# Attention value products gathered into one run per head pair, with new homes for the transposed probability tiles of the third part

A Trainium2 kernel in Tile, reviewed for correctness before it was run.

## The reference

~~~python
import math
import jax, jax.numpy as jnp
from jax import lax
import numpy as np
D_MODEL = 2048
BATCH = 1
SEQ = 512
DEPTH = 1
HEAD_DIM = 64
A_HEADS = 16
A_KV_HEADS = 2
WINDOW = 128
BLOCK = 128
B_HEADS = 16
KV_RANK = 256
IDX_HEADS = 16
IDX_DIM = 64
TOPK_MAX = 256
NUM_BUCKETS = 32
MAX_DISTANCE = 128
D_FF = 5632
CONV_WIDTH = 3
EPS = 1e-6
NEG_INF = -1e30
IDX_SCALE = IDX_DIM ** -0.5 * IDX_HEADS ** -0.5
MIX_WIDTH = (A_HEADS + B_HEADS) * HEAD_DIM
A_Q = A_HEADS * HEAD_DIM
A_KV = A_KV_HEADS * HEAD_DIM
B_Q = B_HEADS * HEAD_DIM
I_Q = IDX_HEADS * IDX_DIM
IN_WIDTH = A_Q + 2 * A_KV + B_Q + KV_RANK + I_Q + IDX_DIM + IDX_HEADS
SPLIT_POINTS = (
    A_Q,
    A_Q + A_KV,
    A_Q + 2 * A_KV,
    A_Q + 2 * A_KV + B_Q,
    A_Q + 2 * A_KV + B_Q + KV_RANK,
    A_Q + 2 * A_KV + B_Q + KV_RANK + I_Q,
    A_Q + 2 * A_KV + B_Q + KV_RANK + I_Q + IDX_DIM,
)
kernel_name = "hymba_swa_dsa_convffn_adaln"
def rms_norm(x, g):
    xf = x.astype(jnp.float32)
    y = xf * lax.rsqrt(jnp.mean(xf * xf, axis=-1, keepdims=True) + EPS)
    return (y * g.astype(jnp.float32)).astype(x.dtype)
def rel_bucket(dist):
    n = jnp.maximum(dist, 0)
    max_exact = NUM_BUCKETS // 2
    nf = jnp.maximum(n, 1).astype(jnp.float32)
    large = max_exact + (jnp.log(nf / max_exact) / math.log(MAX_DISTANCE / max_exact)
                         * (NUM_BUCKETS - max_exact)).astype(jnp.int32)
    large = jnp.minimum(large, NUM_BUCKETS - 1)
    return jnp.where(n < max_exact, n, large)
def swa_attention(q, k, v, sinks, rel_table):
    Bsz, T, H, D = q.shape
    nblk = T // BLOCK
    G = H // A_KV_HEADS
    qb = q.reshape(Bsz, nblk, BLOCK, A_KV_HEADS, G, D)
    pad = ((0, 0), (BLOCK, 0), (0, 0), (0, 0))
    kp = jnp.pad(k, pad).reshape(Bsz, nblk + 1, BLOCK, A_KV_HEADS, D)
    vp = jnp.pad(v, pad).reshape(Bsz, nblk + 1, BLOCK, A_KV_HEADS, D)
    kb = jnp.concatenate([kp[:, :-1], kp[:, 1:]], axis=2)
    vb = jnp.concatenate([vp[:, :-1], vp[:, 1:]], axis=2)
    s = jnp.einsum('bnqkgd,bnskd->bnkgqs', qb, kb).astype(jnp.float32) * (D ** -0.5)
    i = jnp.arange(BLOCK, dtype=jnp.int32)[:, None]
    j = jnp.arange(2 * BLOCK, dtype=jnp.int32)[None, :]
    dist = i + BLOCK - j
    in_window = (dist >= 0) & (dist < WINDOW)
    key_pos = jnp.arange(nblk, dtype=jnp.int32)[:, None, None] * BLOCK - BLOCK + j[None]
    valid = in_window[None] & (key_pos >= 0)
    bias = jnp.transpose(rel_table[rel_bucket(dist)], (2, 0, 1))
    bias = bias.reshape(A_KV_HEADS, G, BLOCK, 2 * BLOCK).astype(jnp.float32)
    s = jnp.where(valid[None, :, None, None], s + bias[None, None], NEG_INF)
    sink = sinks.astype(jnp.float32).reshape(A_KV_HEADS, G)[None, None, :, :, None, None]
    m = jnp.maximum(jnp.max(s, axis=-1, keepdims=True), sink)
    e = jnp.exp(s - m)
    p = e / (jnp.sum(e, axis=-1, keepdims=True) + jnp.exp(sink - m))
    o = jnp.einsum('bnkgqs,bnskd->bnqkgd', p.astype(v.dtype), vb)
    return o.reshape(Bsz, T, H * D)
def dsa_attention(q, c_kv, w_uk, w_uv, q_idx, k_idx, w_idx, rel_table):
    Bsz, T, H, D = q.shape
    nblk = T // BLOCK
    topk = min(TOPK_MAX, T // 4)
    scale = D ** -0.5
    key_pos = jnp.arange(T, dtype=jnp.int32)
    def one_block(blk):
        start = blk * BLOCK
        qpos = start + jnp.arange(BLOCK, dtype=jnp.int32)
        qi = lax.dynamic_slice_in_dim(q_idx, start, BLOCK, axis=1)
        wi = lax.dynamic_slice_in_dim(w_idx, start, BLOCK, axis=1)
        qb = lax.dynamic_slice_in_dim(q, start, BLOCK, axis=1)
        dots = jnp.einsum('bqhd,bsd->bqhs', qi, k_idx).astype(jnp.float32)
        index_score = jnp.einsum('bqh,bqhs->bqs', wi.astype(jnp.float32),
                                 jax.nn.relu(dots)) * IDX_SCALE
        causal = key_pos[None, :] <= qpos[:, None]
        index_score = jnp.where(causal[None], index_score, NEG_INF)
        _, sel = lax.top_k(index_score, topk)
        c_sel = jax.vmap(lambda ck, ix: ck[ix])(c_kv, sel)
        q_lat = jnp.einsum('bqhd,hrd->bqhr', qb, w_uk)
        s = jnp.einsum('bqhr,bqkr->bqhk', q_lat, c_sel).astype(jnp.float32) * scale
        dist = qpos[None, :, None] - sel
        bias = jnp.moveaxis(rel_table[rel_bucket(dist)], -1, 2).astype(jnp.float32)
        s = jnp.where((dist >= 0)[:, :, None, :], s + bias, NEG_INF)
        p = jax.nn.softmax(s, axis=-1).astype(c_sel.dtype)
        o_lat = jnp.einsum('bqhk,bqkr->bqhr', p, c_sel)
        o = jnp.einsum('bqhr,hrd->bqhd', o_lat, w_uv)
        return o.reshape(Bsz, BLOCK, H * D)
    out = lax.map(one_block, jnp.arange(nblk, dtype=jnp.int32))
    return jnp.transpose(out, (1, 0, 2, 3)).reshape(Bsz, T, H * D)
def conv_ffn(h, w_up, conv_w, conv_b, w_down):
    u, g = jnp.split(h @ w_up, 2, axis=-1)
    u = lax.conv_general_dilated(
        u, conv_w[:, None, :], window_strides=(1,), padding=((CONV_WIDTH - 1, 0),),
        dimension_numbers=('NWC', 'WIO', 'NWC'), feature_group_count=D_FF) + conv_b
    return (jax.nn.silu(u) * g) @ w_down
def setup_inputs(seed: int = 0) -> dict:
    key = jax.random.key(seed)
    ks = jax.random.split(key, 20)
    f32 = jnp.float32
    nrm = lambda k, shape, s: jax.random.normal(k, shape, f32) * s
    return {
        "x": nrm(ks[0], (BATCH, SEQ, D_MODEL), 1.0),
        "c": nrm(ks[1], (BATCH, D_MODEL), 1.0),
        "w_mod": nrm(ks[2], (DEPTH, D_MODEL, 6 * D_MODEL), D_MODEL ** -0.5),
        "b_mod": nrm(ks[3], (DEPTH, 6 * D_MODEL), 0.02),
        "norm_attn": 1.0 + nrm(ks[4], (DEPTH, D_MODEL), 0.02),
        "w_in": nrm(ks[5], (DEPTH, D_MODEL, IN_WIDTH), D_MODEL ** -0.5),
        "attn_sinks": nrm(ks[6], (DEPTH, A_HEADS), 0.5),
        "kv_norm": 1.0 + nrm(ks[7], (DEPTH, KV_RANK), 0.02),
        "w_uk": nrm(ks[8], (DEPTH, B_HEADS, KV_RANK, HEAD_DIM), KV_RANK ** -0.5),
        "w_uv": nrm(ks[9], (DEPTH, B_HEADS, KV_RANK, HEAD_DIM), KV_RANK ** -0.5),
        "rel_bias": nrm(ks[10], (NUM_BUCKETS, A_HEADS + B_HEADS), 0.3),
        "w_out": nrm(ks[11], (DEPTH, MIX_WIDTH, D_MODEL), MIX_WIDTH ** -0.5),
        "norm_ffn": 1.0 + nrm(ks[12], (DEPTH, D_MODEL), 0.02),
        "w_up": nrm(ks[13], (DEPTH, D_MODEL, 2 * D_FF), D_MODEL ** -0.5),
        "conv_w": nrm(ks[14], (DEPTH, CONV_WIDTH, D_FF), CONV_WIDTH ** -0.5),
        "conv_b": nrm(ks[15], (DEPTH, D_FF), 0.02),
        "w_down": nrm(ks[16], (DEPTH, D_FF, D_MODEL), D_FF ** -0.5),
        "norm_final": 1.0 + nrm(ks[17], (D_MODEL,), 0.02),
    }
def reference(x, c, w_mod, b_mod, norm_attn, w_in, attn_sinks, kv_norm, w_uk, w_uv,
              rel_bias, w_out, norm_ffn, w_up, conv_w, conv_b, w_down, norm_final):
    Bsz, T, _ = x.shape
    rel_a = rel_bias[:, :A_HEADS]
    rel_b = rel_bias[:, A_HEADS:]
    c_act = jax.nn.silu(c)
    for l in range(DEPTH):
        mod = c_act @ w_mod[l] + b_mod[l]
        sh1, sc1, g1, sh2, sc2, g2 = [m[:, None, :] for m in jnp.split(mod, 6, axis=-1)]
        h = rms_norm(x, norm_attn[l]) * (1.0 + sc1) + sh1
        qa, ka, va, qb, ckv, qi, ki, wi = jnp.split(h @ w_in[l], SPLIT_POINTS, axis=-1)
        qa = qa.reshape(Bsz, T, A_HEADS, HEAD_DIM)
        ka = ka.reshape(Bsz, T, A_KV_HEADS, HEAD_DIM)
        va = va.reshape(Bsz, T, A_KV_HEADS, HEAD_DIM)
        qb = qb.reshape(Bsz, T, B_HEADS, HEAD_DIM)
        ckv = rms_norm(ckv, kv_norm[l])
        qi = qi.reshape(Bsz, T, IDX_HEADS, IDX_DIM)
        out_a = swa_attention(qa, ka, va, attn_sinks[l], rel_a)
        out_b = dsa_attention(qb, ckv, w_uk[l], w_uv[l], qi, ki, wi, rel_b)
        mix = jnp.concatenate([out_a, out_b], axis=-1) @ w_out[l]
        x = x + g1 * mix
        h = rms_norm(x, norm_ffn[l]) * (1.0 + sc2) + sh2
        x = x + g2 * conv_ffn(h, w_up[l], conv_w[l], conv_b[l], w_down[l])
    return rms_norm(x, norm_final)
_drawn_inputs = setup_inputs
def setup_inputs(seed=0):
    import zlib
    import numpy as np
    out = dict(_drawn_inputs(seed))
    spreads = {}
    factors = {'norm_attn': 5.738,
     'attn_sinks': 38.955,
     'kv_norm': 8.0,
     'norm_ffn': 4.123,
     'conv_b': 6.907,
     'norm_final': 8.224}
    for name, (base, spread) in spreads.items():
        noise = np.random.default_rng([zlib.crc32(name.encode()), seed]).standard_normal(out[name].shape)
        drawn = base * np.exp(spread * noise) if base else spread * noise
        out[name] = __import__('jax').numpy.asarray(drawn.astype(out[name].dtype))
    for name, factor in factors.items():
        out[name] = (out[name] * factor).astype(out[name].dtype)
    return out
~~~

## The kernel before

This version passed the check below.

Parts that the change does not touch are left out, as marked.

~~~python
from contextlib import ExitStack, contextmanager
import concourse.bass as bass
import concourse.tile as tile
from concourse import mybir
from concourse.masks import make_identity
from concourse._compat import with_exitstack
F32 = mybir.dt.float32
F32R = mybir.dt.float32r
AF = mybir.ActivationFunctionType
OP = mybir.AluOpType
PSUM = bass.MemoryType.PSUM
DRAM = bass.MemoryType.DRAM
P = 128
T = 512
D = 2048
KT = D // P
NB = T // P
FF = 5632
FT = FF // P
HEADS = 16
NEG = 1e30
EPS = 1e-6
TOPK = 128
KEYW = 4 * P + 80
AHEAD_LOAD = 5
RAW, PAIRS = 5, 3
AHEAD_SPLIT = 3
@with_exitstack
def hybrid_trunk(ctx, tc, xT, cT, wm, bm, nrm, wik, wiq, wi1, sinks, kvn, wuk, wuv, rel, onehot,
                 wo, wup, cw, cb, wdn, out):
    nc = tc.nc
    act, dve, pe, pool, sp = nc.scalar, nc.vector, nc.tensor, nc.gpsimd, nc.sync
    class Counted:
        def __init__(self, to):
# ... lines 35 to 44 left out
        def transpose(self, out, x, eye):
            self.count(out, x)
            return self.to.transpose(out, x, eye)
    pe = Counted(pe)
    const = ctx.enter_context(tc.tile_pool(name="const", bufs=1))
    ringc = tc.tile_pool(name="ring", bufs=1, side="right")
    ring = ringc.__enter__()
    big = ctx.enter_context(tc.tile_pool(name="big", bufs=1))
    class Pieces:
        def __init__(self, tiles):
            self.t, self.n = tiles, KT // len(tiles)
        def __getitem__(self, key):
            return self.t[key[1] // self.n][:, key[1] % self.n]
    def whole(name):
        return [Pieces([big.tile([P, 4, T], F32R, tag=f"b{'hl'[i]}{j}", name=f"{name}{'hl'[i]}{j}")
                        for j in range(4)]) for i in range(2)]
    h1h, h1l = whole("h1")
    psp = ctx.enter_context(tc.tile_pool(name="psum", bufs=1, space=PSUM))
    banks = {"acc": 2, "sc": 3, "tp": 2, "o": 1}
    sc_turn = [0]
    def bank(tag, name, shape=(P, T)):
# ... lines 66 to 68 left out
        return psp.tile(list(shape), F32, tag=tag, bufs=banks.get(tag, 1), name=name)
# ... lines 70 to 76 left out
    dram = ctx.enter_context(tc.tile_pool(name="scratch", bufs=1, space=DRAM))
    identr = const.tile([P, P], F32R, name="identr")
    ones = const.tile([P, P], F32, name="ones")
# ... lines 80 to 83 left out
    epsc = const.tile([P, 9], F32, name="epsc")[:, 0:1]
    pool.memset(epsc, EPS)
    def load_const(ap, shape, name):
        t = const.tile(shape, F32, name=name)
        pool.dma_start(t, ap)
        return t
    first = {n: (const.tile(shape, F32, name=n), ap) for n, ap, shape in (
        ("c_sb", cT, [P, KT]), ("sink_sb", sinks, [P, HEADS]), ("bm_sb", bm, [P, 24, 4]),
        ("nrm_sb", nrm, [P, 3, KT]))}
    c_sb, sink_sb, bm_sb, nrm_sb = [t for t, _ in first.values()]
    rel_sb = const.tile([33, 32], F32, name="rel_sb")
    pool.memset(rel_sb[32:33], -NEG)
    pool.dma_start(rel_sb[0:32], rel)
    ixc = tc.tile_pool(name="ix", bufs=1)
    ix = ixc.__enter__()
    qi = [ix.tile([P, T], F32, tag=f"m{i}", name=f"qi{i}") for i in range(8)]
    cact = c_sb
    cpad = ix.tile([P, KT, 32], F32, name="cpad")
    pool.memset(cpad, 0.0)
    onepad = const.tile([P, 32], F32, name="onepad")
    pool.memset(onepad, 0.0)
    pool.memset(onepad[:, 0:1], 1.0)
    mod = const.tile([P, 24, 4], F32, name="mod")
    a1 = const.tile([P, KT], F32, name="a1")
    a2 = const.tile([P, KT], F32, name="a2")
# ... lines 109 to 116 left out
    nsink = const.tile([P, HEADS], F32, name="nsink")
    mixd = [dram.tile([P, T], F32, name=f"mixd{i}") for i in range(KT)]
    biasd = dram.tile([32, 2, 1024], F32, name="biasd")
# ... lines 120 to 123 left out
    def pair_tile(name):
        return ring.tile([P, 2, 512], F32, tag="two", bufs=PAIRS, name=name)
    def load_raw(src, name):
        t = ring.tile([P, 512], F32, tag="raw", bufs=RAW, name=name)
# ... lines 128 to 130 left out
    def split(raw, lo, n, name):
        hi_t = ring.tile([P, 512], F32R, tag="whi", bufs=4, name=f"{name}h")
        lo_t = ring.tile([P, 512], F32R, tag="wlo", bufs=4, name=f"{name}l")
# ... lines 134 to 136 left out
    def mm3(ps, wh, wl, ah, al, start, stop):
        pe.matmul(ps, wh, ah, start=start, stop=False)
        pe.matmul(ps, wh, al, start=False, stop=False)
        pe.matmul(ps, wl, ah, start=False, stop=stop)
    def keep_busy(n, name, src):
        ps = bank("o", name)
        for i in range(n):
            pe.matmul(ps[:, :P], ones, src[:, :P], start=True, stop=True)
    def rstd_of(*a, **k):
        return list(rstd_parts(*a, **k))[1]
    def rstd_parts(accs, n, name, get, diag, nb=NB, busy=0):
        ps = get(f"{name}s")
        for b in range(nb):
            for i, a in enumerate(accs):
                pe.matmul(ps[:, b:b + 1], a[:, P * b:P * b + P], ones[:, 0:1],
                          start=i == 0, stop=i == len(accs) - 1)
        if busy:
            keep_busy(busy, f"{name}b", accs[0])
        r = const.tile([P, NB], F32, tag="rms", bufs=1, name=f"{name}r")
# ... lines 156 to 161 left out
        for b in range(nb):
            pe.matmul(out[:, P * b:P * b + P], ones, diag[:, P * b:P * b + P], start=True, stop=True)
        yield out
    def modulate(hi_t, lo_t, xk, a, b):
# ... lines 166 to 173 left out
    def mod_load(g, q, mp, bufs):
        t = mp.tile([P, 4, 512], F32, tag="mraw", bufs=bufs, name=f"mraw{g}_{q}")
        sp.dma_start(t, wm[g, q])
        return t
    def mod_acc(accs, t, kt):
        acc = accs[kt % len(accs)]
        if kt < len(accs):
            tc.keep_in_program_order(dve.tensor_scalar(acc, t, cact[:, kt:kt + 1], None, OP.mult))
        else:
            tc.keep_in_program_order(dve.scalar_tensor_tensor(acc, t, cact[:, kt:kt + 1], acc, OP.mult, OP.add))
    def mod_rows(ps, t, q, start, stop):
        for k in range(4):
            pe.matmul(ps[32 * k:32 * k + 32], cpad[:, 4 * q + k], t[:, k], start=start, stop=stop)
    def mod_cols(ps, accs):
        for i in range(4):
            for a in accs:
                pe.matmul(ps[:, i:i + 1], a[:, P * i:P * i + P], ones[:, 0:1],
                          start=a is accs[0], stop=a is accs[-1])
    def mod_accs(g, mp, bufs, n=1):
        return [mp.tile([P, 512], F32, tag=f"macc{i}", bufs=1 if i else bufs, name=f"macc{g}_{i}") for i in range(n)]
# ... lines 194 to 204 left out
    def mod_gen(groups, load, depth, mp, get, behind=0, bufs=1):
# ... lines 206 to 208 left out
        def columns(g, acc):
            ps = get(f"mps{g}")
            mod_cols(ps, acc)
            return lambda: tc.keep_in_program_order(
                dve.tensor_tensor(mod[:, g], ps[:, 0:4], bm_sb[:, g], OP.add))
        for i, (g, kt) in enumerate(pieces):
            if due and i > due[0][0]:
                if bufs == 1:
                    yield
                middle.append(columns(*due.pop(0)[1:]))
            if i + depth - 1 < len(pieces):
                tiles.append(load(*pieces[i + depth - 1]))
            if kt == 0:
                acc = mod_accs(g, mp, bufs)
            mod_acc(acc, tiles.pop(0), kt)
            if kt == KT - 1:
                due.append((i + behind, g, acc))
            yield
        for _ in range(behind):
# ... lines 228 to 231 left out
    active, idle = [], []
    middle = []
    def start(gen, delay=0, low=False):
        def run():
            for _ in range(delay):
                yield
            yield from gen
        (idle if low else active).append(run())
    paced = []
    def pace(gen, every):
        paced.append([gen, every, pe.cols])
    def run_paced(all_of=False):
        for e in list(paced):
            while all_of or pe.cols >= e[2]:
                e[2] += e[1]
                if next(e[0], StopIteration) is StopIteration:
                    paced.remove(e)
                    break
    def run_middle():
        todo = list(middle)
        middle.clear()
        for f in todo:
            f()
# ... lines 255 to 261 left out
    def finish_all():
        run_paced(True)
        while active or idle or middle:
            step()
    class Raw:
# ... lines 267 to 281 left out
    def unit_slots(src, name, ps_of, acts, after):
        raw = Raw(src, f"{name}r")
        box = {}
        def mm(s):
# ... lines 286 to 293 left out
            return f
        return [Slot(raw, s, mm(s), (lambda: after(box["ps"])) if s == 3 else None) for s in range(4)]
    def drive(slots, lo, hi, halves=False, ahead=AHEAD_LOAD):
        for i in range(lo, hi):
            for j in range(i, min(i + ahead + 1, len(slots))):
                slots[j].load()
            for j in range(i, min(i + min(ahead, AHEAD_SPLIT) + 1, len(slots))):
                slots[j].split()
            if halves:
# ... lines 303 to 313 left out
    with tc.tile_pool(name="ph0", bufs=1) as p0:
        xn = [p0.tile([P, 4, T], F32, name=f"xn{i}") for i in range(4)]
        ORD = (["c_sb"],["sink_sb"],["bm_sb","nrm_sb"])
# ... lines 317 to 320 left out
        def fetch_keys(j):
            t = p0.tile([P, 2, KEYW], F32, tag="kraw", bufs=2, name=f"wik{j}")
# ... lines 323 to 334 left out
        def fill(n):
            for _ in range(n):
# ... lines 337 to 351 left out
                accs = maccs[j]
                if k < len(accs):
                    dve.tensor_scalar(accs[k], fetched[j, q][:, kt % 4], cact[:, kt:kt + 1], None, OP.mult)
                else:
                    acc = accs[k % len(accs)]
                    dve.scalar_tensor_tensor(acc, fetched[j, q][:, kt % 4], cact[:, kt:kt + 1], acc, OP.mult, OP.add)
        fill.at = 0
        cps, kws = {}, {}
        def split0(j):
# ... lines 361 to 363 left out
            wkh = p0.tile([P, 2, 80], F32R, tag="wkh", bufs=2, name=f"wkh{j}")
            wkl = p0.tile([P, 2, 80], F32R, tag="wkl", bufs=2, name=f"wkl{j}")
# ... lines 366 to 368 left out
        for n in ORD[0]:
            sp.dma_start(*first[n])
        sp.dma_start(xn[1], xT[1])
        for n in ORD[1]:
            sp.dma_start(*first[n])
        for i in range(2, 4):
            sp.dma_start(xn[i], xT[i])
        for n in ORD[2]:
            sp.dma_start(*first[n])
        fetch_mod(0)
        fetch_keys(0)
# ... lines 380 to 384 left out
        for kt in range(KT):
# ... lines 386 to 389 left out
            else:
                dve.tensor_tensor(sq, xk, xk, OP.mult)
            pe.matmul(srow[32 * (kt % 4):32 * (kt % 4) + 32], onepad, sq, start=kt < 4, stop=kt >= 12)
        sums = qi[0]
        act.copy(sums, srow)
        rs = p0.tile([P, T], F32, name="rs1")
        rs_ps = rstd_of([sums], D, "rs1ps", lambda n: bank("tp", n), qi[6])
        for kt in range(2):
            dve.tensor_tensor(xn[0][:, kt], xn[0][:, kt], rs_ps, OP.mult)
# ... lines 399 to 467 left out
        FK, FQ, CO, PO, LO = (4, 2, 4, 4, 5)
        def bias0():
            t = xn[0]
            for i in range(2):
                ps = bank("tp", f"relps{i}", (32, T))
                pe.matmul(ps, rel_sb, t[:33, i], start=True, stop=True)
                act.mul(t[:32, 2 + i], ps, -1.0)
                for k in range(2):
                    pool.dma_start(biasd[:, k, T * i:T * i + T], t[:32, 2 + i])
        BL, B0 = 3, 3
        for j in range(8):
# ... lines 479 to 485 left out
            if j < 7:
                for i in range(8):
                    todo[i] = [lambda: fill(min(FQ, 16 * (j + 2) - fill.at))]
                todo[CO].append(lambda: cols0(j + 1))
                todo[PO].append(lambda: post0(j + 1))
                todo[LO].append(lambda: lo0(j + 1))
                todo[LO].append(lambda: split0(j + 1))
            qi0(j, todo)
    dve.tensor_scalar(nsink, sink_sb, -1.0, None, OP.mult)
    p1c = tc.tile_pool(name="ph1", bufs=1, reuse_waits="tile")
    p1 = p1c.__enter__()
    def acc_ps(name):
        return bank("acc", f"{name}ps")
# ... lines 499 to 502 left out
    def tmp_t(name, shape=(P, T)):
        return p1.tile(list(shape), F32, tag="tmp", bufs=2, name=name)
    def stack_q(ps, scale, name):
        q = p1.tile([P, 2, T], F32R, tag="q", bufs=2, name=name)
# ... lines 507 to 512 left out
    def score(ps, q, h, b, kh, kl, k0, k1, hide=None):
        qc = slice(P * b, P * b + P)
        pe.matmul(ps, q[:, h, qc], kh[:, k0:k1], start=True, stop=False)
        if hide is not None:
            pe.matmul(ps, identr, hide, start=False, stop=False)
        pe.matmul(ps, q[:, h, qc], kl[:, k0:k1], start=False, stop=True)
    def dup_k(src, row, kh, kl):
        act.copy(kh[0:64], src)
# ... lines 521 to 524 left out
    ETS = 4
    ki = p1.tile([P, 4, T], F32R, tag="k", bufs=1, name="ki")
    wic = p1.tile([P, NB, 16], F32, name="wic")
    isc = [None] + [p1.tile([P, P * (b + 1)], F32, tag=f"isc{b}", name=f"isc{b}") for b in range(1, NB)]
    keep = [None] * NB
    def index_gen():
# ... lines 531 to 533 left out
        for b in range(NB):
            pe.transpose(wps[:, 16 * b:16 * b + 16], wit[:, P * b:P * b + P], ident[0:16, 0:16])
        dve.tensor_copy(wic, wps[:, 0:16 * NB].rearrange("p (a b) -> p a b", a=NB))
        for i in range(8):
            for h in range(2):
                hd = 2 * i + h
                dps = []
                for b in range(1, NB):
                    dp = sc_ps(f"dots{hd}_{b}")
                    score(dp[:, :P * (b + 1)], q, h, b, ki[:, 0], ki[:, 1], 0, P * (b + 1))
                    dps.append(dp)
                if h and i < 7:
                    nxt = stack_q(qi[i + 1], 1.0, f"qs{i + 1}")
# ... lines 547 to 559 left out
    def select_gen():
# ... lines 561 to 567 left out
        for b in range(1, NB):
            top[b] = p1.tile([P, rounds, 8], F32, name=f"top{b}")
            wk[b] = p1.tile([P, P * (b + 1)], F32, tag=f"wk{b}", name=f"wk{b}")
# ... lines 571 to 586 left out
        for b in range(1, NB):
            thr = top[b][:, rounds - 1, 7:8]
            cnt = p1.tile([P, 1], F32, name=f"cnt{b}")
# ... lines 590 to 597 left out
            keep[b] = p1.tile([P, P * (b + 1)], F32R, tag=f"wk{b}", name=f"keep{b}")
            dve.tensor_scalar(keep[b], isc[b], 1.0, -NEG, OP.subtract, OP.mult)
            yield
    ch = p1.tile([P, 2, T], F32R, name="ch")
    cl = p1.tile([P, 2, T], F32R, name="cl")
    va = p1.tile([P, NB, P], F32, name="va")
    ka = p1.tile([P, 4, T], F32R, tag="ka", bufs=1, name="ka")
# ... lines 605 to 607 left out
    def keys_gen():
        cf, csq = [], []
        for i in range(2):
            cf.append(p1.tile([P, T], F32, tag="s", bufs=2, name=f"cf{i}", padded_shape=[P, 1280]))
            csq.append(p1.tile([P, T], F32, tag="et", bufs=ETS, name=f"csq{i}"))
            act.activation(csq[i], key_ps[f"ckv{i}"], AF.Square)
            act.copy(cf[i], key_ps[f"ckv{i}"])
        kar = p1.tile([P, T], F32, tag="et", bufs=ETS, name="kar")
        act.copy(kar, key_ps["ka"])
        vat = p1.tile([P, T], F32, tag="et", bufs=ETS, name="vat")
        act.copy(vat, key_ps["va"])
        yield
        krs = p1.tile([P, T], F32, tag="et", bufs=ETS, name="krs")
        act.copy(krs, rstd_of(csq, 256, "kvss", lambda n: tp_ps(n, (P, T)), krs))
        for g in range(2):
            dup_k(kar[64 * g:64 * g + 64], 64 * g, ka[:, 2 * g], ka[:, 2 * g + 1])
        yield
        tps = tp_ps("vatp")
        for b in range(NB):
            pe.transpose(tps[:, b], vat[:, P * b:P * b + P], ident)
        dve.tensor_copy(va, tps)
        for i in range(2):
# ... lines 630 to 633 left out
    class Head:
        def __init__(self, name, tb_src, q, h, kh, kl, spans, nsk, sink, mask, v_of):
            self.name, self.tb_src, self.q, self.h, self.kh, self.kl = name, tb_src, q, h, kh, kl
            self.spans, self.nsk, self.sink, self.mask, self.v_of = spans, nsk, sink, mask, v_of
            jobs = []
            for b in range(NB):
                o, k0, n = spans[b]
                jobs += [(b, k0 // P + j, o + P * j, j == 0, j == n // P - 1) for j in range(n // P)]
            self.parts = [jobs[g:g + 4] for g in range(0, len(jobs), 4)]
            self.ets = {}
        def third(self):
            if len(self.parts) < 3:
                return False
            turn_s[0] += 1
            return turn_s[0] % 3 == 0
        def load(self):
            self.nt = self.tb_src.shape[-1]
            self.tb = p1.tile([P, T], F32, tag="tb", bufs=2, name=f"tb{self.name}")
            sp.dma_start(self.tb[:, :self.nt], self.tb_src)
        def scores(self):
            name, spans = self.name, self.spans
            if self.third():
                s = p1.tile([P, 1280], F32, tag="ka", name=f"s{name}", padded_shape=[P, 4 * T])
            else:
                s = p1.tile([P, 1280], F32, tag="s", bufs=2, name=f"s{name}")
            self.s = s
            nm = p1.tile([P, NB], F32, tag="nm", bufs=3, name=f"nm{name}")
            den = self.den = p1.tile([P, NB], F32, tag="den", bufs=3, name=f"den{name}")
            banks, used, where = [], [], [None] * NB
            for b in sorted(range(NB), key=lambda b: -spans[b][2]):
                n = spans[b][2]
                for i in range(len(banks)):
                    if used[i] + n <= T:
                        break
                else:
                    i = len(banks)
                    banks.append(sc_ps(f"sc{name}_{i}"))
                    used.append(0)
                where[b] = banks[i][:, used[i]:used[i] + n]
                used[i] += n
                score(where[b], self.q, self.h, b, self.kh, self.kl, spans[b][1], spans[b][1] + n, self.mask[b])
            for b in sorted(range(NB), key=lambda b: -spans[b][2]):
                o, k0, n = spans[b]
                bias = self.tb[:, self.nt - n:self.nt]
                dve.tensor_tensor_reduce(s[:, o:o + n], where[b], bias, 1.0, self.nsk, OP.add, OP.min,
                                         accum_out=nm[:, b:b + 1])
                act.activation(s[:, o:o + n], s[:, o:o + n], AF.Exp, bias=nm[:, b:b + 1], scale=-1.0,
                               accum_out=den[:, b:b + 1])
            if self.sink is not None:
                self.es = p1.tile([P, NB], F32, tag="es", bufs=3, name=f"es{name}")
                act.activation(self.es, nm, AF.Exp, bias=self.sink)
        def norm(self):
            s, den = self.s, self.den
            if self.sink is not None:
                dve.tensor_tensor(den, den, self.es, OP.add)
            dve.reciprocal(den, den)
            for b in range(NB):
                o, k0, n = self.spans[b]
                act.mul(s[:, o:o + n], s[:, o:o + n], den[:, b:b + 1])
        def turn(self, p):
            part = self.parts[p]
            tp = tp_ps(f"tp{self.name}_{p}")
            et = p1.tile([P, 4, P], F32, tag="et", bufs=ETS, name=f"et{self.name}_{p}")
            for i, (b, kt, c, first, last) in enumerate(part):
                pe.transpose(tp[:, i], self.s[:, c:c + P], ident)
            act.copy(et[:, :len(part)], tp[:, :len(part)])
            self.ets[p] = et
    def pair_gen(heads, o_of, done):
        def turns(p):
            for h in heads:
                h.turn(p)
        def product(p):
            for i in range(len(heads[0].parts[p])):
                for x in heads:
                    b, kt, c, first, last = x.parts[p][i]
                    pe.matmul(o_of()[64 * x.h:64 * x.h + 64, P * b:P * b + P], x.v_of(kt), x.ets[p][:, i],
                              start=first, stop=last)
        for x in heads:
            x.load()
        yield
        heads[0].scores()
        yield
        heads[0].norm()
        heads[1].scores()
        yield
        heads[1].norm()
        yield
        turns(0)
        if len(heads[0].parts) == 2:
            middle.append(lambda: turns(1))
            yield
            product(0)
            middle.append(lambda: (product(1), done()))
            yield
        else:
            yield
            product(0)
            turns(1)
            middle.append(lambda: (product(1), turns(2)))
            yield
            product(2)
            done()
    mixa = {}
    env = {"kept": set()}
    def out_box(i):
        box = {}
        def get():
            if "t" not in box:
                box["t"] = bank("o", f"o{i}")
            return box["t"]
        def finish():
            if i < 8:
                mixa[i] = ix.tile([P, T], F32, tag=f"m{i}", name=f"mixa{i}")
                act.copy(mixa[i], get())
                return
            if "mh" in env:
                split_to(env["mh"][:, i], env["ml"][:, i], get())
                env["kept"].add(i)
                return
            mx = tmp_t(f"mx{i}")
            act.copy(mx, get())
            act.dma_start(mixd[i], mx)
        return get, finish
    def a_after(i):
        def f(ps):
            q = stack_q(ps, -0.125, f"qa{i}")
            g = i // 4
            get, finish = out_box(i)
            spans = [(P, 0, P)] + [(256 * b, P * (b - 1), 256) for b in range(1, NB)]
            heads = [Head(f"a{2 * i + h}", toeplitz(0, 2 * i + h, 256), q, h, ka[:, 2 * g], ka[:, 2 * g + 1], spans,
                          nsink[:, 2 * i + h:2 * i + h + 1], sink_sb[:, 2 * i + h:2 * i + h + 1], [None] * NB,
                          lambda kt: va[:, kt, 64 * g:64 * g + 64]) for h in range(2)]
            start(pair_gen(heads, get, finish))
        return f
    kb, vb = {}, {}
    def prep_gen(i):
        wr = p1.tile([P, 2 * P], F32, tag="wuk", bufs=1, name=f"wukr{i}")
        sp.dma_start(wr, wuk[i].rearrange("p a b -> p (a b)"))
        if i % 2 == 0:
            wv = tmp_t(f"wuvr{i}")
            sp.dma_start(wv, wuv[i // 2].rearrange("p a b -> p (a b)"))
        yield
        wh, wl = split(wr, 0, 2 * P, f"wuk{i}")
        yield
        kp = tp_ps(f"kbp{i}", (P, T))
        for r in range(2):
            c = slice(P * r, P * r + P)
            mm3(kp, wh[:, c], wl[:, c], ch[:, r], cl[:, r], r == 0, r == 1)
        k = p1.tile([P, 4, T], F32R, tag="k", bufs=1, name=f"kb{i}")
        for h in range(2):
            own = slice(64 * h, 64 * h + 64)
            dup_k(kp[own], 64 * h, k[:, h], k[:, 2 + h])
        kb[i] = k
        yield
        if i % 2:
            return
        wh, wl = [t.rearrange("p (a b) -> p a b", a=2) for t in split(wv, 0, 512, f"wuv{i}")]
        yield
        v = p1.tile([P, NB, 2 * P], F32, tag="v", bufs=2, name=f"vb{i}")
        for half in range(2):
            vp = tp_ps(f"vbp{i}_{half}", (P, 2, 2 * P))
            for b in range(2):
                kc = slice(P * (2 * half + b), P * (2 * half + b) + P)
                for r in range(2):
                    pe.matmul(vp[:, b], ch[:, r, kc], wh[:, r], start=r == 0, stop=False)
                    pe.matmul(vp[:, b], ch[:, r, kc], wl[:, r], start=False, stop=False)
                    pe.matmul(vp[:, b], cl[:, r, kc], wh[:, r], start=False, stop=r == 1)
            act.copy(v[:, 2 * half:2 * half + 2], vp)
            yield
        vb[i], vb[i + 1] = v[:, :, :P], v[:, :, P:]
    def b_after(i):
        def f(ps):
            q = stack_q(ps, -0.125, f"qb{i}")
            get, finish = out_box(8 + i)
            spans = [(0, 0, 128), (128, 0, 256), (384, 0, 384), (768, 0, 512)]
            heads = [Head(f"b{2 * i + h}", toeplitz(1, 2 * i + h, 512), q, h, kb[i][:, h], kb[i][:, 2 + h], spans,
                          3e38, None, keep, lambda kt, h=h: vb[i][:, kt, 64 * h:64 * h + 64]) for h in range(2)]
            start(pair_gen(heads, get, finish))
            if i < 7:
                start(prep_gen(i + 1), 1)
        return f
    h1 = lambda: (h1h, h1l)
    slots = []
    marks = {}
    for i in range(8):
        slots += unit_slots(wi1[i], f"qa{i}", acc_ps, h1, a_after(i))
    marks["qb0"] = len(slots)
    for i in range(8):
        slots += unit_slots(wi1[8 + i], f"qb{i}", acc_ps, h1, b_after(i))
# ... lines 823 to 827 left out
    def squares(dt, name):
        xk = env["x2"][dt // 4][:, dt % 4]
        if dt == 0:
            env["sacc"] = env["px"].tile([P, T], F32, tag="sacc", bufs=1, name=f"{name}acc")
            act.activation(env["sacc"], xk, AF.Square)
        else:
            sq = env["px"].tile([P, T], F32, tag="mt", bufs=4, name=f"{name}{dt}")
            act.activation(sq, xk, AF.Square)
            dve.tensor_tensor(env["sacc"], env["sacc"], sq, OP.add)
    def norm_rows(name):
        rs = env["px"].tile([P, T], F32, tag="rs", bufs=1, name=name)
        keep_busy(9, f"{name}a", env["x2"][3][:, 2])
        return rstd_of([env["sacc"]], D, f"{name}ps", w_ps, rs, busy=3)
    def wo_after(dt):
# ... lines 842 to 847 left out
        return f
    wo_units = [unit_slots(wo[dt], f"wo{dt}", w_ps, lambda: (env["mh"], env["ml"]), wo_after(dt))
                for dt in range(KT)]
    marks["wo"] = len(slots)
    slots += wo_units[0][:3] + wo_units[1][:3] + [wo_units[0][3], wo_units[1][3]]
    for u in wo_units[2:]:
        slots += u
    marks["ff"] = len(slots)
    class Rows:
        def __init__(self, tiles, part):
# ... lines 858 to 861 left out
    x2d = [dram.tile([P, 4, T], F32, name=f"x2d{i}") for i in range(4)]
    actd = [dram.tile([P, 4, T], F32, name=f"actd{i}") for i in range(FT // 4)]
    total = [[dram.tile([P, 2, T], F32, name=f"total{h}_{dq}") for dq in range(4)] for h in range(2)]
    W = T // 2
    BLK = 8 * W
    ORDER = (1, 2, 6, 5, 7, 3, 4)
    NP = 3
    GROUPS = FT // 8
    form = {}
    cut_turn = [2]
    def cut(x, name, keep=False):
        w = env["px0"].tile([P, 2, 1024], F32R, tag=f"x2_{cut_turn[0] % 4}", name=f"w{name}")
# ... lines 874 to 899 left out
    def fr_tile(tag, name):
        return env["fr"].tile([P, 1024], F32, tag=tag, name=name)
# ... lines 902 to 908 left out
    def duo_load(f, tag):
# ... lines 910 to 913 left out
        else:
            t = env["raw2"].tile([P, 1024], F32, tag=tag, name=f"r{tag}{f}")
# ... lines 916 to 955 left out
    class Duo:
# ... lines 957 to 966 left out
        def mm(self, w):
# ... lines 968 to 977 left out
            for k in range(8):
                wh, wl = [x[:, P * k:P * k + P] for x in w]
                x = form[i][k]
                pe.matmul(ps, wh, x, start=new and k == 0, stop=False, **go)
                pe.matmul(ps[:, 0], wl, x[:, 0], start=False, stop=k == 7, **go)
        def after(self):
            start(self.out())
        def out(self):
            f, box, i = self.f, self.box, ORDER[self.pos]
            ut = env["ut"]
            if i == 1:
                box["u"] = ut.tile([P, 2, T], F32, tag="u", bufs=2, name=f"ut{f}")
# ... lines 990 to 994 left out
            elif i == 5:
                box["g"] = ut.tile([P, 3, W], F32, tag="g", bufs=2, name=f"gt{f}")
# ... lines 997 to 1005 left out
            else:
# ... lines 1007 to 1011 left out
                y = ut.tile([P, T], F32, tag="y", bufs=2, name=f"y{f}")
# ... lines 1013 to 1017 left out
    def t_forms():
# ... lines 1019 to 1022 left out
        for i in (6, 7, 4):
            t = made[i] = tt.tile([P, 2, 8, W], F32R, tag=f"t{i}", name=f"t{i}_up")
# ... lines 1025 to 1038 left out
    def place(tag, name, shape=(P, 2, 1024), dt=F32):
        return big.tile(list(shape), dt, tag=f"b{tag}", name=name)
# ... lines 1041 to 1060 left out
    def act_form(g, pos):
        p11, p21, p12, p22 = [stage(g, k, c) for k in range(2) for c in range(2)]
        spare = down_t["spare"].rearrange("p (a b) -> p a b", a=4) if pos > 1 else None
        if pos in (0, 2, 4):
            t = env["tt"].tile([P, 4, 4, W], F32R, tag=("t6", "t7", "t4")[pos // 2], name=f"af{g}_{pos}")
# ... lines 1066 to 1120 left out
    DORDER = (1, 5, 6, 3, 7, 2, 4)
# ... lines 1122 to 1129 left out
    def evac_place():
        ev_turn[0] += 1
        return down_t["e"][ev_turn[0] % len(down_t["e"])]
    class Down:
        def __init__(self, n, pos, p, box):
# ... lines 1135 to 1147 left out
        def mm(self, w):
            box, i, n = self.box, DORDER[self.pos], self.n
            new = i in (1, 2, 5)
            if new and self.p == 0:
                tags = {1: ("acc", "acc") if n % 2 == 0 else ("tp", "tp")}.get(i, ("sc0", "sc1"))
                box["x" if i == 1 else "y"] = [psp.tile([P, T], F32, tag=t, bufs=banks.get(t, 1), name=f"p{n}_{i}_{b}")
# ... lines 1154 to 1156 left out
            for b, ps in enumerate(box["y" if i in (2, 5, 3) else "x"]):
                tok = slice(P * b, P * b + P)
                for k in range(2):
                    kt = 2 * self.p + k
                    wh, wl = [x[:, T * k:T * k + T] for x in w]
                    pe.matmul(ps, ah[:, kt, tok], wh, start=new and kt == 0, stop=False, **go)
                    pe.matmul(ps, ah[:, kt, tok], wl, start=False, stop=False, **go)
                    pe.matmul(ps, al[:, kt, tok], wh, start=False, stop=kt == 3, **go)
        def after(self):
            start(self.out())
# ... lines 1167 to 1178 left out
    LAST = (0, 2, 1, 3)
    def join_gen():
# ... lines 1181 to 1188 left out
        for j, dq in enumerate(LAST):
            for i in range(4):
                ps = p_ps(f"cT{dq}_{i}", (P, 4, P))
                for tb in range(NB):
                    pe.transpose(ps[:, tb], ct[j % 2][tb // 2][:, tb % 2, P * i:P * i + P], ident)
                xk = env["x2"][dq][:, i]
                dve.scalar_tensor_tensor(xk, ps.rearrange("p a b -> p (a b)"), mcol(5, 4 * dq + i), xk, OP.mult, OP.add)
# ... lines 1196 to 1231 left out
    def last_acts():
        t = env["tt"].tile([P, 2, 4, T], F32R, tag="t7", name="lasta")
# ... lines 1234 to 1236 left out
    def last_slots(pos, half):
# ... lines 1238 to 1241 left out
        def row(i):
            dt = 4 * dq + i
            first, last = (pos, i) == (0, 0), (pos, i) == (3, 3)
            xk = env["x2"][dq][:, i, tok]
            dve.scalar_tensor_tensor(xk, box["ps"][i], mcol(5, dt), xk, OP.mult, OP.add)
            sq = env["sum3"]
            if not first:
                sq = env["mt"]()[:, :n]
            act.activation(sq, xk, AF.Square)
            if last:
                env["sq3"] = sq
            elif not first:
                dve.tensor_tensor(env["sum3"], env["sum3"], sq, OP.add)
            act.mul(xk, xk, nrm_sb[:, 2, dt:dt + 1])
# ... lines 1256 to 1278 left out
    def finish_half(half, tok):
# ... lines 1280 to 1289 left out
        for q in LAST:
            if not half:
                yield
            for lo, hi in ((0, 1), (1, 4)) if half and q == 0 else ((0, 4),):
                x = env["x2"][q][:, lo:hi, tok]
                dve.tensor_tensor(x, x, rs[:, :n].unsqueeze(1).to_broadcast([P, hi - lo, n]), OP.mult)
                sp.dma_start(out[q][:, lo:hi, tok], x)
    h2 = lambda: env["h2"]
    u_ps = lambda name: bank("acc", f"{name}ps")
    g_ps = lambda name: bank("tp", f"{name}ps")
    for f in range(NP):
        us = unit_slots(wup[2 * f], f"u{f}", u_ps, h2, u_after(f))
        gs = unit_slots(wup[2 * f + 1], f"g{f}", g_ps, h2, g_after(f))
        if f == 0:
            first = us, gs
        elif f == 1:
            slots += [x for three in zip(*first, us) for x in three] + gs
        else:
            slots += us + gs
    marks["duo"] = len(slots)
    for f in range(NP, FT):
        box = {}
        slots += [Duo(f, pos, box) for pos in range(7)]
    marks["down"] = len(slots)
    for n in range(2 * GROUPS):
        box = {}
        slots += [Down(n, pos, p, box) for pos in range(7) for p in range(2)]
    marks["last"] = len(slots)
    for half in range(2):
        for pos in range(4):
# ... lines 1320 to 1326 left out
    def raw_mod(g, kt):
        t = env["ut"].tile([P, 512], F32, tag="mr", bufs=2, name=f"mraw{g}_{kt}")
# ... lines 1329 to 1339 left out
    low_by[0] = dve
    pace(mod_gen(range(8, 14), ring_mod, 5, p1, sc_ps, 2, 2), 4700)
    drive(slots, marks["qb0"], marks["wo"], True)
    env["mh"], env["ml"] = mh, ml = whole("m")
# ... lines 1344 to 1363 left out
    frc = tc.tile_pool(name="fr", bufs=1, reuse_waits="tile")
    env["fr"] = ctx.enter_context(frc)
    env["px0"] = ctx.enter_context(tc.tile_pool(name="px0", bufs=1, reuse_waits="tile"))
    pxc = tc.tile_pool(name="ph3", bufs=1, side="right", reuse_waits="tile")
    env["px"] = px = pxc.__enter__()
    env["x2"] = [env["px0"].tile([P, 4, T], F32, tag=f"x2_{i}", name=f"x2_{i}") for i in range(4)]
    sp.dma_start(env["x2"][0], xT[0])
    def px_mod(g, kt):
        t = px.tile([P, 512], F32, tag="mraw", bufs=8, name=f"mraw{g}_{kt}")
# ... lines 1373 to 1388 left out
    env["fq"] = [big.tile([P, 2, 2, 2, W], F32R, tag=f"b{'hl'[q % 2]}{q // 2}", name=f"h2_{q}") for q in range(8)]
    env["h2"] = [Rows(env["fq"], i) for i in range(2)]
    halves = lambda x: x.rearrange("p (a b) -> p a b", a=2)
    for i in range(4):
        for kt in range(4 * i, 4 * i + 4):
# ... lines 1394 to 1398 left out
    env["tt"] = ctx.enter_context(tc.tile_pool(name="tt", bufs=1, reuse_waits="tile"))
# ... lines 1400 to 1407 left out
    rawc = tc.tile_pool(name="raw2", bufs=1, side="right", reuse_waits="tile")
# ... lines 1409 to 1411 left out
    utc = tc.tile_pool(name="ut", bufs=1, side="right", reuse_waits="tile")
# ... lines 1413 to 1416 left out
    def stage0(k, c):
        t = env["raw2"].tile([P, 1024], F32, tag="abed"[2 * k + c], name=f"stage0_{k}{c}")
# ... lines 1419 to 1448 left out
    evc = ctx.enter_context(tc.tile_pool(name="ev", bufs=1, side="right", reuse_waits="tile"))
    down_t["e"] += [evc.tile([P, 1024], F32, name=f"ev{j}") for j in range(2, 4)]
    pxr = ctx.enter_context(tc.tile_pool(name="ph5f", bufs=1, side="right", reuse_waits="tile"))
    down_t["a2"] = pxr.tile([P, 2, 1024], F32, tag="x2b_3", name="rawa2")
# ... lines 1453 to 1456 left out
    for j, i in enumerate(LAST):
        drive(slots, at, at + 28)
        at += 28
        x2b[i] = pxr.tile([P, 4, T], F32, tag=f"x2b_{i}", name=f"x2b_{i}")
        tc.keep_in_program_order(sp.dma_start(x2b[i], x2d[i]))
    env["x2"] = [x2b[i] for i in range(4)]
    last_load()
    drive(slots, at, marks["last"] - 10)
    t = env["tt"].tile([P, 4, 2, T], F32, tag="t6", name="ct")
    env["ct"] = [[t[:, 2 * j + h] for h in range(2)] for j in range(2)]
    start(join_gen())
    drive(slots, marks["last"] - 10, marks["last"] - 6)
    last_acts()
    drive(slots, marks["last"] - 6, marks["last"])
    env["join"] = True
    t = env["tail"] = env["tt"].tile([P, 8, T], F32, tag="t4", name="tail")
# ... lines 1473 to 1476 left out
    env["mt"] = mt
    drive(slots, marks["last"], len(slots), ahead=12)
    finish_all()
def _bucket(dist):
# ... lines 1481 to 1485 left out
def kernel(x, c, w_mod, b_mod, norm_attn, w_in, attn_sinks, kv_norm, w_uk, w_uv, rel_bias, w_out,
# ... lines 1487 to 1500 left out
    wm = w_mod[0].reshape(4, 4, P, 6, D)
    first = wm[:, :, :, :2].reshape(4, 4, P, 2, 8, 256).transpose(4, 0, 2, 1, 3, 5).reshape(8, 4, P, 4, 512)
    rest = wm[:, :, :, 2:].reshape(4, 4, P, 16, 512).transpose(3, 0, 2, 1, 4)
    bmc = b_mod[0].reshape(6, KT, P)
# ... lines 1505 to 1519 left out
    arrays = {
        "xT": x[0].T.reshape(4, 4, P, T).transpose(0, 2, 1, 3),
        "cT": cols(c[0]),
        "wm": np.concatenate([first, rest]),
        "bm": np.concatenate([bfirst, brest], axis=1),
        "nrm": np.stack([cols(norm_attn[0]), cols(norm_ffn[0]), cols(norm_final)], axis=1),
# ... lines 1526 to 1542 left out
    for name, a in arrays.items():
        a = np.ascontiguousarray(a)
        feeds[f"in_{name}_dram"] = a
        args.append(nc.dram_tensor(f"in_{name}_dram", a.shape, _mybir.dt.from_np(a.dtype), kind="ExternalInput").ap())
    args.append(nc.dram_tensor("out_0_dram", (4, P, 4, T), F32, kind="ExternalOutput").ap())
# ... lines 1548 to 1553 left out
~~~

## The change

Each three-part pair of heads used to interleave its transposes with its value products, part by part. The new version transposes all parts first and then issues every value product of the pair in one unbroken run of matmuls, which keeps the tensor engine dense and makes the two- and three-part cases share one path. Long heads now hold six transposed tiles at once while the `et` ring has four slots, so the third part's two tiles go into the 2 KiB-per-partition buffers of the index-selection stage, `wk3` and `isc3`, and no SBUF is added.

~~~diff
--- before.py
+++ after.py
@@ -692,23 +692,25 @@
                 act.mul(s[:, o:o + n], s[:, o:o + n], den[:, b:b + 1])
         def turn(self, p):
             part = self.parts[p]
             tp = tp_ps(f"tp{self.name}_{p}")
-            et = p1.tile([P, 4, P], F32, tag="et", bufs=ETS, name=f"et{self.name}_{p}")
+            home = ("wk3", "isc3")[self.h] if p == 2 else "et"
+            et = p1.tile([P, 4, P], F32, tag=home, bufs=ETS if home == "et" else 1, name=f"et{self.name}_{p}")
             for i, (b, kt, c, first, last) in enumerate(part):
                 pe.transpose(tp[:, i], self.s[:, c:c + P], ident)
             act.copy(et[:, :len(part)], tp[:, :len(part)])
             self.ets[p] = et
     def pair_gen(heads, o_of, done):
         def turns(p):
             for h in heads:
                 h.turn(p)
-        def product(p):
-            for i in range(len(heads[0].parts[p])):
-                for x in heads:
-                    b, kt, c, first, last = x.parts[p][i]
-                    pe.matmul(o_of()[64 * x.h:64 * x.h + 64, P * b:P * b + P], x.v_of(kt), x.ets[p][:, i],
-                              start=first, stop=last)
+        def products():
+            for p in range(len(heads[0].parts)):
+                for i in range(len(heads[0].parts[p])):
+                    for x in heads:
+                        b, kt, c, first, last = x.parts[p][i]
+                        pe.matmul(o_of()[64 * x.h:64 * x.h + 64, P * b:P * b + P], x.v_of(kt), x.ets[p][:, i],
+                                  start=first, stop=last)
         for x in heads:
             x.load()
         yield
         heads[0].scores()
@@ -718,22 +720,14 @@
         yield
         heads[1].norm()
         yield
         turns(0)
-        if len(heads[0].parts) == 2:
-            middle.append(lambda: turns(1))
-            yield
-            product(0)
-            middle.append(lambda: (product(1), done()))
-            yield
-        else:
-            yield
-            product(0)
-            turns(1)
-            middle.append(lambda: (product(1), turns(2)))
-            yield
-            product(2)
-            done()
+        middle.append(lambda: turns(1))
+        yield
+        if len(heads[0].parts) == 3:
+            turns(2)
+        middle.append(lambda: (products(), done()))
+        yield
     mixa = {}
     env = {"kept": set()}
     def out_box(i):
         box = {}
~~~

## The check

The check is the build for the chip, then a run in the instruction-level simulator with its race detector on. The run must end, and the outputs must be finite and agree with the reference within bounds. The ways it can end:

A. it passes
B. a data race: two accesses to the same memory (SBUF, PSUM or DRAM) that nothing orders, a PSUM bank conflict among them
C. a semaphore race: a wait that different increments can meet, or an increment or clear that is not ordered with a wait and can change what the wait sees
D. deadlock or hang: instructions wait on each other for ever, whether the build finds the cycle, the simulator stops, or the run times out
E. NaN or inf turns up in an output or on the way
F. wrong values: finite, but they differ from the reference by more than the check allows
G. a read of memory that was never written or still holds another tile's data, or an access out of bounds
H. the build refuses the kernel: no space, an operand or instruction that the hardware rules do not allow, or a check of the builder such as low-precision accumulation
I. the chip stops the program with an error

## The review, before the run

**Which heads reach the new branch.** Sliding-window heads have spans 128 + 3·256 = 896, so 7 jobs and 2 parts, and `p == 2` never occurs. Sparse heads have 128 + 256 + 384 + 512 = 1280, so 10 jobs and 3 parts. `self.h` is 0 or 1 within a pair, so in all eight sparse pairs head 0 writes its third tile into `wk3` and head 1 into `isc3`, each with `bufs=1`.

**`isc3`.** The earlier owner is `isc[3]`. Its last visible reader is `dve.tensor_scalar(keep[b], isc[b], ...)`, before any sparse head scores. Its slot can be released by then, so this half is sound by itself.

**`wk3`.** The earlier owner is not only the scratch `wk[3]`. The selection stage ends with `keep[b] = p1.tile([P, P * (b + 1)], F32R, tag=f"wk{b}", name=f"keep{b}")`, so `keep[3]` occupies the single `wk3` slot.

`keep` is passed as the mask to every sparse head (`3e38, None, keep, ...`). `scores()` reads it as `self.mask[b]`, through `pe.matmul(ps, identr, hide, ...)`. All 16 sparse heads read `keep[3]`, and the last read is in the scores of head b15. No visible line copies the mask elsewhere.

**What orders the two.** A tile's release depends on all its accessors. The copy `act.copy(et[:, :len(part)], ...)` for b0's third part therefore waits for the scores of b15. The question is whether those scores can run without that copy.

- Pair 0's `products()` and `done()` need `ets[2]` of head 0, so the single `o` bank (`"o": 1`) stays with pair 0.
- Pair 1 can score and transpose parts 0 and 1, but its products need `o`. Its four `et` tiles then fill the ring (`ETS = 4`), and pair 2's `turns(0)` has no slot.
- The PSUM tile for b0's third part waits for the blocked copy and holds one of the two `tp` banks. b2's third part, next in line for `wk3`, takes the other. `prep_gen` also needs `tp` to build later `kb` and `vb`.
- Each sparse head needs three `sc` banks (512; 384+128; 256), drained into `s` tiles. Only three `s` slots exist (`s` twice, `ka` once), and they empty only through `tp` transposes.

Pairs 2 to 7 cannot all finish scoring, so b15's scores never run, `keep[3]` is never released, and b0's copy never gets its slot. This is a closed cycle over slots, which the scheduler reports at build time. If the slot were instead handed over early, later heads would read another tile's bytes, but the release rule excludes that.

**Checked and found safe.**

- Size and dtype: `[P, 4, P]` F32 is 2 KiB per partition, equal to `[P, 512]`, so neither tag grows.
- `et` ring: parts 0 and 1 of two heads make four tiles against four slots, and later pairs' turns are traced after this pair's products.
- Accumulation: the Trainium skill's PSUM page says a first matmul clears written bits over its bank and quadrants. The jobs for one head run through block b before b+1 starts, in the old order, and the heads use separate partition halves. No open group is cleared.
- Step order: `middle` runs `turns(1)` before the queued `(products(), done())`, and `turns(2)` is called before that entry is appended. `finish_all` drains `middle`.
- Uninitialised reads: part 2 has two jobs, and the copy and the products touch only those two columns of `et`.
- Numerics: the products and their order within each head are unchanged.

**Least trusted place:** `home = ("wk3", "isc3")[self.h] if p == 2 else "et"`, because `wk3` still belongs to the live mask `keep[3]`.

Chances: A 3%, B 1%, C 1%, D 87%, E 0%, F 1%, G 5%, H 2%, I 0%.

Forecast: D

## The result

The version deadlocked.

~~~text
DeadlockException: Deadlock detected!
Tile mh0_5643 (needed by I-5651, InstTensorCopy from kernel.py::170) is waiting for a slot of tag 'bh0' of pool 'big' (bufs=1); all of that tag's slots are held by h1h0_64.
Tile mh1_5644 (needed by I-5700, InstTensorCopy from kernel.py::170) is waiting for a slot of tag 'bh1' of pool 'big' (bufs=1); all of that tag's slots are held by h1h1_65.
Tile etb0_2_4079 (needed by I-4082, InstTensorCopy from kernel.py::700) is waiting for a slot of tag 'wk3' of pool 'ph1' (bufs=1); all of that tag's slots are held by keep3_3723.
Tile o9_4408 (needed by I-4409, InstMatmult from kernel.py::44) is waiting for a slot of tag 'o' of pool 'psum' (bufs=1); all of that tag's slots are held by o8_4138.
Tile tpb3_2_4344 (needed by I-4346, InstMatmult from kernel.py::47) is waiting for a slot of tag 'tp' of pool 'psum' (bufs=2); all of that tag's slots are held by tpb0_2_4078, tpb2_2_4339.
Tile tbb8_4839 (needed by I-4840, InstDMACopy from kernel.py::652) is waiting for a slot of tag 'tb' of pool 'ph1' (bufs=2); all of that tag's slots are held by tbb6_4585, tbb7_4587.
Tile mraw10_10_4562 (needed by I-4563, InstDMACopy from kernel.py::1319) is waiting for a slot of tag 'two' of pool 'ring' (bufs=3); all of that tag's slots are held by mraw10_4_4432, mraw10_6_4496, mraw10_8_4513.
Tile wukr6_5204 (needed by I-5205, InstDMACopy from kernel.py::765) is waiting for a slot of tag 'wuk' of pool 'ph1' (bufs=1); all of that tag's slots are held by wukr5_4939.
Tile qb7r_1_5094 (needed by I-5095, InstDMACopy from kernel.py::128) is waiting for a slot of tag 'raw' of pool 'ring' (bufs=5); all of that tag's slots are held by qb6r_0_4753, qb6r_1_4802, qb6r_2_4852, qb6r_3_4945, qb7r_0_5046.
Tile qb5_5089 (needed by I-5090, InstActivation from kernel.py::509) is waiting for a slot of tag 'q' of pool 'ph1' (bufs=2); all of that tag's slots are held by qb3_4544, qb4_4797.
If the tiles on a line above must be live at the same time, raise bufs= for their tag or give some of them another tag.
  line 1542, in kernel: with _tile.TileContext(nc) as tc:
~~~

## The repair

A later version passed the same check. Against the failing version:

~~~diff
--- before.py
+++ after.py
@@ -687,20 +687,23 @@
             if self.sink is not None:
                 dve.tensor_tensor(den, den, self.es, OP.add)
             dve.reciprocal(den, den)
             for b in range(NB):
                 o, k0, n = self.spans[b]
                 act.mul(s[:, o:o + n], s[:, o:o + n], den[:, b:b + 1])
         def turn(self, p):
             part = self.parts[p]
             tp = tp_ps(f"tp{self.name}_{p}")
-            home = ("wk3", "isc3")[self.h] if p == 2 else "et"
-            et = p1.tile([P, 4, P], F32, tag=home, bufs=ETS if home == "et" else 1, name=f"et{self.name}_{p}")
+            name = f"et{self.name}_{p}"
+            if p < 2:
+                et = p1.tile([P, 4, P], F32, tag="et", bufs=ETS, name=name)
+            else:
+                et = (ix, p1)[self.h].tile([P, 4, P], F32, tag=("cpad", "isc3")[self.h], name=name)
             for i, (b, kt, c, first, last) in enumerate(part):
                 pe.transpose(tp[:, i], self.s[:, c:c + P], ident)
             act.copy(et[:, :len(part)], tp[:, :len(part)])
             self.ets[p] = et
     def pair_gen(heads, o_of, done):
         def turns(p):
             for h in heads:
                 h.turn(p)
         def products():
~~~

## Why

The fault is in `turn`: `home = ("wk3", "isc3")[self.h] if p == 2 else "et"`. With `bufs=1`, head 0 of every sparse pair writes its third part into the only slot of `wk3`. Earlier in code order, that slot goes to `keep[b] = p1.tile([P, P * (b + 1)], F32R, tag=f"wk{b}", name=f"keep{b}")` for `b` equal to 3. That tile is a live mask, not finished scratch.

`b_after` passes `keep` to all 16 sparse heads. Each head reads `keep[3]` in `scores()`, through `pe.matmul(ps, identr, hide, start=False, stop=False)`. A tile is released only after all its accessors, so the slot is not free before the scores of head b15.

In code order:

- The holder comes first: `keep3_3723`. The waiter comes later: `etb0_2_4079`, needed by I-4082 at line 700, the `act.copy` in `turn`.
- The readers that must still run come after the waiter. `tbb6_4585` is the bias table of head b6, and that head's `scores()` follows its `load()`. Heads b6 to b15 therefore all read `keep[3]` after tile 4079.

The scheduler may run later ready work ahead of the waiter, so this would be harmless if all those scores could run first. They cannot.

- `tpb0_2_4078` keeps one of the two `tp` banks, because its copy has no destination. `tpb2_2_4339` has the other: b2's third part also goes to `wk3` and comes after b0's. `tpb3_2_4344` waits for a bank, and every later `tp` tile is behind it.
- `o8_4138` is pair 0's output bank. It is released only after `products()` has read b0's third part, so `o9_4408` waits.
- `tbb8_4839` waits for `tb`, still held by `tbb6_4585` and `tbb7_4587`. The `scores()` of b6 and b7 read those tables and had not finished. `qb5_5089` shows the same: `qb3_4544`, the query tile of b6 and b7, is still held.

So b0's copy waits for scores up to b15. Those scores wait for slots that come free only after work behind b0's copy.

The `mh0` and `mh1` lines fit as consequences. They want the slots of `h1h0_64` and `h1h1_65`, which the stalled projections still read. The `raw` and `wuk` lines fit the same stall. The message does not settle why the modulation tiles of `two` are held. It also does not name the resource that stops b6: there is no line for `s`, `sc` or `et`. A likely route is `kp = tp_ps(f"kbp{i}", (P, T))` in `prep_gen`, behind the stalled `tp` queue, since b6 needs `kb[3]`.

In the repair, `p < 2` keeps the `et` ring, and head 0's third part goes to tag `cpad` in pool `ix`. Leaving `wk3` removes the edge from b0's copy to `keep[3]`. `cpad` is `[P, KT, 32]` F32, 2 KiB per partition, the same as `[P, 4, P]`. Its only visible reader is `mod_rows`; the later `mod_gen` path uses `mod_cols`. No sparse head reads it as input. Within the new homes, b2's third part waits only for pair 0's products, which can now run. This is a cure, not a silenced check.

Head 1 stays in `isc3` and the repaired version passes, so that half was sound. The diff also leaves `products()` and the new step order alone, so gathering the products was not the fault. The `name` variable and the dropped explicit `bufs=1` have no part in it, since both pools have `bufs=1`.

## On a chip

The scheduler found the cycle at build time, so no program reached a chip. By the code, waits that honoured these releases would never be met, and handing `wk3` over early would overwrite a mask that later sparse heads still read. The Trainium skill's "Debugging Trainium Hangs" page names an unsatisfiable set of dependencies as a cause of kernel hangs; neither outcome was run.

## The review in hindsight

The forecast and the cause were right. The deciding step was to ask who had `wk3` last: "The earlier owner is not only the scratch `wk[3]`". The review then followed `keep` through `self.mask[b]` to the scores of b15, and showed that b0's copy must wait for them.

It also tested whether the later scores could run ahead of the copy. It foresaw the hold on `o` and on both `tp` banks, with b2's third part in the second one, as the message shows. Its judgement that `isc3` "is sound by itself" is borne out by the repair, which keeps it.

Two links are not confirmed. The review expected pair 2's `turns(0)` to stop at the `et` ring and the scores to stop at the `s` slots, and the message has no line for either. `tp`, where b3's third part already waits, accounts for pair 2's turns without `et`.

## What to carry to other kernels

When a tile moves to the tag of an older buffer with `bufs=1`, find every tile that uses the tag and take the last one before the new tile in code order as the owner, since a tag may pass from scratch to a result that lives on. Then find that owner's last access. If it comes after the new tile's first write, count whether the remaining accesses can all run ahead within the slots and PSUM banks that the stalled work leaves free. A matching size says nothing about lifetime: `wk3` was large enough and still live, while `isc3` and `cpad` were accepted.
